# A change to a kernel

A Trainium2 kernel in raw Bass. Each change is traced through the code before it is run; then its result is given, and at the end why.

## The inputs

From the reference program:

~~~python
D_MODEL = 1024
BATCH = 1
SEQ = 128
DEPTH = 2
DEC_BATCH = 1
DEC_SEQ = 128
PAST_LEN = 128
GRID_W = 64
MA_HEADS = 4
MA_DK = 128
MA_DV = 128
MA_CHUNK = 64
NA_HEADS = 8
NA_DH = 64
NA_KR_MAX = 8
NA_KC = 16
NA_QB = 16
NA_KB = NA_QB + NA_KC
CTX_QBLOCK = 128
HG_HEADS = 4
HG_DK = 128
HG_DV = 128
HG_CHUNK = 32
BRANCH_W = 512
MA_W = MA_HEADS * MA_DK
NA_W = NA_HEADS * NA_DH
HG_W = HG_HEADS * HG_DK
N_GROUPS = 4
EXP_PER_GROUP = 4
N_EXPERTS = N_GROUPS * EXP_PER_GROUP
TOP_K_INNER = 2
D_EXPERT = 512
ROPE_BASE = 10000.0
LN_EPS = 1e-5
RMS_EPS = 1e-6
DEEPNORM_ALPHA = (2 * DEPTH) ** 0.25
DEEPNORM_BETA = (8 * DEPTH) ** -0.25
IN_SIZES = (MA_W, MA_W, MA_HEADS * MA_DV, MA_HEADS * MA_DV,
            MA_HEADS, MA_HEADS, MA_HEADS, MA_HEADS,
            NA_W, NA_W, NA_W,
            HG_W, HG_W, HG_W, HG_HEADS * HG_DV, HG_HEADS * HG_DV,
            D_MODEL, D_MODEL, D_MODEL)
N_IN = sum(IN_SIZES)
kernel_name = "hybrid_mlstm_natten_hgrn2_hmoe_diffusion_step"
~~~

The reference program's inputs, by name, type and shape:

~~~text
x_prompt: float32 [1, 128, 1024]
x_sample: float32 [1, 128, 1024]
c: float32 [1, 1024]
cache_na_k: float32 [1, 2, 8, 128, 64]
cache_na_v: float32 [1, 2, 8, 128, 64]
state_mlstm_C: float32 [1, 2, 2, 4, 128, 128]
state_mlstm_n: float32 [1, 2, 2, 4, 128]
state_mlstm_m: float32 [1, 2, 2, 4]
state_hgrn: float32 [1, 2, 2, 4, 128, 128]
c_ctx: float32 [1024]
w_mod: float32 [2, 1024, 6144]
b_mod: float32 [2, 6144]
w_in: float32 [2, 1024, 9232]
b_in: float32 [2, 9232]
mlstm_fbias: float32 [2, 2, 4]
hgrn_lb_logits: float32 [2, 2, 512]
na_rpb: float32 [2, 8, 15, 31]
w_branch: float32 [2, 3, 512, 1024]
w_out: float32 [2, 1024, 1024]
ln_g: float32 [2, 2, 1024]
ln_b: float32 [2, 2, 1024]
w_rg: float32 [2, 1024, 4]
w_re: float32 [2, 1024, 16]
w_e1: float32 [2, 16, 1024, 512]
w_e3: float32 [2, 16, 1024, 512]
w_e2: float32 [2, 16, 512, 1024]
~~~

## The kernel

This version passes the check below. Parts that the changes do not touch are left out, as marked.

~~~python
from contextlib import ExitStack
import numpy as np
import concourse.bass as bass
from concourse import mybir
F32 = mybir.dt.float32
U8 = mybir.dt.uint8
I32 = mybir.dt.int32
ALU = mybir.AluOpType
ACT = mybir.ActivationFunctionType
X = mybir.AxisListType.X
P = 128
D = 1024
DEPTH = 2
G = 2
KT = D // P
W = 512
HEADS = 4
DK = 128
NAH, NAD = 8, 64
# ... lines 20 to 23 left out
NEG = -1.0e30
TINY, LN_MAX = 1.0e-19, 1.0e19
# ... lines 26 to 34 left out
CAP = P // 2
# ... lines 36 to 39 left out
CF_F, CF_B, CQ, CI, AQ, AK, AV, AO, BQ, BK, BV, CG = range(12)
CHUNK_COL = [3600, 4112, 4624, 5136, 0, 512, 1024, 1536, 2064, 2576, 3088, 5648] + [6160 + W * j for j in range(6)]
GATES_COL = 2048
GATE_BUF = [CF_F, CF_B, CQ, CI, AQ, AK]
LEVELS = [64, 32, 16, 8, 4, 2, 1]
NL = len(LEVELS)
# ... lines 46 to 49 left out
SHIFT, SCALE, GATE = (0, 3), (1, 4), (2, 5)
def mod_row(vec, half_, g):
    return 2 * (2 * vec + half_) + g
# ... lines 53 to 57 left out
assert len(MOD_SLOT) == N_MOD
def fields(sizes):
    at, out = 0, {}
    for name, n in sizes:
        out[name] = (at, n)
# ... lines 63 to 78 stand in the diff
    T_ROUNDS += [("max", _g, 0), ("decay", _g, 0), ("turn", _g, 0), ("scores", _g, 0), ("read_f", _g, 0), ("read_b", _g, 0)]
    T_ROUNDS += [("state", 0, 0), ("norm_state", 0, 0)] if _g == 0 else [("inter_b", 1, 0)]
    T_ROUNDS += [("gate", _g, 0)]
for _g in range(G):
    T_ROUNDS += [("na_turn", _g, 0)] + [("na_cache", _g, 0)] * (_g == 1)
    for _p in range(2):
        T_ROUNDS += [("na_scores", _g, _p), ("na_probs", _g, _p), ("na_out", _g, _p)]
NH, NT = len(H_ROUNDS), len(T_ROUNDS)
# ... lines 87 to 93 stand in the diff
        q = max([q] + [ready_quarter(c, g) for c, g in needs(r)])
        at.append(q)
        q += 1 + SPARE.get(r[0], 0)
    return at
def h_needs(r):
    kind, g, _ = r
    return {"prep": [(CQ, g)], "out": [(CI, g)], "gate": [(CG, g)]}.get(kind, [])
def t_needs(r):
    kind, g, _ = r
    return {"turn": [(AK, g)], "read_f": [(AV, g)], "gate": [(AO, g)], "na_turn": [(BK, g)], "na_out": [(BV, g)]}.get(kind, [])
TURN_AT = QUARTERS - 4
LB_AT = 8
H_AT = plan(H_ROUNDS, 0, h_needs)
# ... lines 107 to 109 left out
def build(nc, dram, out):
    ctx = ExitStack()
    with ctx:
        def sb(name, shape, dt=F32):
            return ctx.enter_context(nc.sbuf_tensor(name, shape, dt))
        def sem(name):
            return ctx.enter_context(nc.semaphore(name))
# ... lines 117 to 123 stand in the diff
        ch = sb("ch", [P, G, 12, W])
        lb = sb("lb", [P, 2, W])
        scT = sb("scT", [P, KT, G])
        scZ = sb("scZ", [P, KT, ZC + MROWS])
        rows = sb("rows", [P, W])
        row_mem = nc.dram_tensor("row_mem", (DEPTH, MROWS * W), F32, kind="Internal").ap()
        mod = sb("mod", [P, 4, MROWS])
        hbuf = sb("hbuf", [P, 13 * W])
# ... lines 132 to 143 stand in the diff
        y = hbuf[:, 0:4 * W].rearrange("p (g n) -> p g n", g=G)
        lnb = hbuf[:, 4 * W:8 * W].rearrange("p (a n) -> p a n", a=2)
        gate_b = hbuf[:, 8 * W:12 * W].rearrange("p (a n) -> p a n", a=2 * G)
        lnt = hbuf[:, 12 * W:13 * W]
        row_sum = hbuf[0:MROWS, 12 * W:13 * W]
# ... lines 149 to 157 left out
        chf = ch[:, :, :, :].rearrange("p g c n -> p (g c n)")
# ... lines 159 to 161 left out
        lb_m = chf[:, 18 * W:20 * W].rearrange("p (d n) -> p d n", d=2)
# ... lines 163 to 213 left out
        psum = ctx.enter_context(nc.psum_tensor("psum", [P, 8, W], F32))
        PJ, EX, PP, T = 0, 2, 4, 6
        BRANCH = [AO, BQ, CG]
        TURNED = [T, PP, T]
        BR_BANK = [2, 0]
        SPREAD = [(6, 7), (3, 2)]
        def bank(b, n=1):
# ... lines 221 to 228 stand in the diff
            return ap.unsqueeze(2).to_broadcast([P, 4, n])
        def c_(name):
            a, n = CONST[name]
            return const[:, a:a + n]
        def l_(name):
            a, n = LDATA[name]
            return ldata[:, a:a + n]
        ident = c_("ident")
        ones = c_("ones").to_broadcast([P, P])
        level_mask = c_("level_mask").bitcast(U8).rearrange("p (i n) -> p i n", i=NL)
# ... lines 239 to 245 stand in the diff
        fold = c_("fold")
        rpb = l_("rpb").rearrange("p (a n) -> p a n", a=2)
        w_gates = l_("w_gates").rearrange("p (k n) -> p k n", k=KT)
        w_route = l_("w_route").rearrange("p (k n) -> p k n", k=KT)
        m0 = l_("m0").rearrange("p (d g h) -> p d g h", d=2, g=G)
# ... lines 251 to 256 left out
        slot_used = sem("slot_used")
        ln_loaded = sem("ln_loaded")
        silu_c = sem("silu_c")
        exp_c = sem("exp_c")
        lb_max = sem("lb_max")
# ... lines 262 to 267 stand in the diff
        xt_filled = sem("xt_filled")
        xt_read, xt_read_act = sem("xt_read"), sem("xt_read_act")
        mod_ready = sem("mod_ready")
        rows_summed = sem("rows_summed")
        rows_copied = sem("rows_copied")
        rows_stored = sem("rows_stored")
        proj_filled = sem("proj_filled")
        proj_read = sem("proj_read")
        sig_exp = sem("sig_exp")
        gates_ready = sem("gates_ready")
# ... lines 278 to 284 stand in the diff
        h_square = sem("h_square")
        t_half = sem("t_half")
        t_back = sem("t_back")
        br_turned = sem("br_turned")
        br_ready = sem("br_ready")
# ... lines 290 to 322 left out
        dve_tick, pool_tick, act_tick, pe_tick, sp_tick = (sem(f"{n}_tick") for n in ("dve", "pool", "act", "pe", "sp"))
# ... lines 324 to 326 left out
        hgrn_stored = sem("hgrn_stored")
        y_stored = sem("y_stored")
        N_STATE = 4 * 16
        class Chain:
            def __init__(self, eng, s, per, index=0):
                self.eng, self.s, self.per, self.index, self.n = eng, s, per, index, 0
            def __call__(self, ins, alone=None):
                self.n += 1
                ins.then_inc(self.s, 1)
                self.eng.wait_ge(self.s, self.index * self.per + self.n)
                if alone is not None:
                    self.eng.sem_inc(alone, 1)
            def close(self):
                assert self.n <= self.per, (self.s, self.n)
                if self.n < self.per:
                    self.eng.sem_inc(self.s, self.per - self.n)
# ... lines 343 to 351 left out
        def step(l, p, e):
            return l * STEPS + p * NE + (e + 1)
        def credit(eng, counts):
            for s, per in counts:
                eng.sem_inc(s, per)
# ... lines 357 to 359 left out
        def skip(eng, l, counts):
            for s, per in counts:
                eng.wait_ge(s, (l * PASSES + 1) * (NE * per) + per)
                eng.sem_inc(s, (PASSES - 1) * NE * per)
        def fullest_expert(eng, l):
            eng.wait_ge(fullest_ready, l + 1)
            eng.sem_inc(ticks[eng], 1)
# ... lines 367 to 375 left out
        N_HALF = {"forget": 2, "decay": 1, "gate": 1, "na_scores": 1}
        half_before = [sum(N_HALF.get(r[0], 0) for r in T_ROUNDS[:n]) for n in range(NT)]
        halves = sum(N_HALF.get(r[0], 0) for r in T_ROUNDS)
        def half(l, n, i=0):
            return l * halves + (half_before[n] + i + 1)
        def in_order(h_round, t_round, q):
            for n in range(NH):
                if H_AT[n] == q:
                    h_round(n)
            for n in range(NT):
                if T_AT[n] == q:
                    t_round(n)
        T_CHUNK = {(kind, g): c for g in range(G) for kind, c in (("turn", AK), ("read_f", AV), ("na_turn", BK), ("na_out", BV))}
# ... lines 389 to 395 stand in the diff
                sp.dma_start(ring[:, j, :], dram["stream"][l * SLOTS + i]).then_inc(slot_loaded[j], 16)
            def norm_and_gates(l, sub):
                r = mod_row(GATE[sub], 0, 0)
                sp.dma_start(lnb, dram["ln"][l * 2 + sub]).then_inc(ln_loaded, 16)
                sp.wait_ge(rows_stored, l * 16 + 16)
                sp.dma_start(gate_b.rearrange("p a n -> p (a n)"),
                             row_mem[l, r * W:(r + 2 * G) * W].unsqueeze(0).to_broadcast([P, 2 * G * W])).then_inc(ln_loaded, 16)
            with sp.Fori(0, DEPTH) as l:
                def small_data():
                    sp.dma_start(ldata[:, :BIG_LDATA], dram["ldata"][l, :, :BIG_LDATA]).then_inc(ldata_loaded, 16)
                    sp.dma_start(lb_e, dram["lb_logits"]).then_inc(ldata_loaded, 16)
                with sp.If(l > 0):
                    sp.wait_ge(ldata_free, l + 1)
                    sp.dma_start(l_("b_rows"), dram["ldata"][l, :, BIG_LDATA:]).then_inc(b_rows_loaded, 16)
                    small_data()
                for i in range(N_MOD + N_IN):
                    load(l, i, i % RING)
                    if i == RING - 1:
                        with sp.If(l < 1):
                            sp.dma_start(l_("b_rows"), dram["ldata"][l, :, BIG_LDATA:]).then_inc(b_rows_loaded, 16)
# ... lines 416 to 418 left out
                    if i in IN_SLOT:
                        c = IN_SLOT.index(i)
                        sp.wait_ge(proj_read, l * (2 * N_IN) + (2 * c + 2))
                        sp.dma_start(bias_ring[:, c % RING, :], dram["b_in"][l * N_IN + c]).then_inc(bias_loaded[c % RING], 16)
                for i in range(N_MOD + N_IN, FIRST_EXPERT_SLOT):
                    load(l, i, i % RING)
                    if i == N_MOD + N_IN:
                        sp.wait_ge(h_dve, l * NH + NH)
                        sp.wait_ge(h_act, l * NH + NH)
                        sp.wait_ge(h_pool, l * NH + NH)
# ... lines 429 to 438 left out
                def no_pass():
                    for j in range(3):
                        sp.wait_ge(slot_loaded[j], arrived_e(l, 1, -1))
                        sp.sem_inc(slot_loaded[j], (PASSES - 1) * 16 * NE)
# ... lines 443 to 450 left out
            sp.wait_ge(hgrn_stored, 16 * DEPTH)
        @block.tensor
        def _(pe):
            pe.sem_inc(slot_used, RING)
# ... lines 455 to 460 left out
            def turn(b, src):
                for j in range(4):
                    mm = pe.transpose(psum[:, b, j * P:(j + 1) * P], src[:, j * P:(j + 1) * P], ident)
                return mm
            def turn_x(l, sub, g, at):
                pe.wait_ge(x_ready, l * 4 + (2 * sub + g + 1))
                for b in range(2):
                    turn(at + b, x[:, g, b * W:(b + 1) * W]).then_inc(xt_filled, 1)
# ... lines 469 to 492 left out
            with pe.Fori(0, DEPTH) as l:
                def h_round(n):
                    kind, g, i = H_ROUNDS[n]
                    if n:
                        pe.wait_ge(h_act, l * NH + n)
                        pe.wait_ge(h_dve, l * NH + n)
                        pe.wait_ge(h_pool, l * NH + n)
                    if kind in ("prep", "silu", "gate"):
                        pe.sem_inc(h_pe, 1)
                    if kind == "turn":
                        turn(EX, ch[:, g, CQ, :])
                        turn(EX + 1, ch[:, g, CF_F, :])
                        turn(PP, ch[:, g, CF_B, :]).then_inc(h_pe, 1)
# ... lines 506 to 535 stand in the diff
                    if n:
                        pe.wait_ge(t_act, l * NT + n)
                        pe.wait_ge(t_dve, l * NT + n)
                        pe.wait_ge(t_pool, l * NT + n)
                    if (kind, g) in T_CHUNK:
                        pe.wait_ge(proj_read, proj(l, T_CHUNK[kind, g], g))
                    mm = None
                    tiles = [slice(h * P, (h + 1) * P) for h in range(HEADS)]
# ... lines 544 to 547 left out
                    if kind == "cumsum":
                        for d in range(2):
                            mm = pe.matmul(psum[:, T, d * 8:d * 8 + 8], tri[d], lf[:, d, :, :].rearrange("p g h -> p (g h)"),
                                           start=True, stop=True)
                    if kind in ("max", "decay"):
# ... lines 553 to 775 left out
                def no_pass():
                    pe.wait_ge(slot_used, used_e(l, 1, 0, -1))
                    pe.sem_inc(slot_used, (PASSES - 1) * 3 * NE)
                    skip(pe, l, PE_STEP)
                further_passes(pe, expert_pass(0), expert_pass, no_pass)
                pe.wait_ge(spread_added, step(l, PASSES, 0) * 4)
        @block.scalar
        def _(act):
# ... lines 784 to 786 left out
            act.activation(mod_scratch, scT[:, :, :], ACT.Exp, scale=-1.0).then_inc(exp_c, 1)
            def modulate(l, sub, g, at):
                act.wait_ge(mod_ready, l * 2 + (sub + 1))
                act.wait_ge(xt_filled, l * 8 + (4 * sub + 2 * g + 2))
                for j in range(4):
                    scale, shift = (mod[:, j, r:r + 1] for r in (mod_row(SCALE[sub], 1, g), mod_row(SHIFT[sub], 1, g)))
                    ins = act.activation(hT[:, 4 + j, g * P:(g + 1) * P], psum[:, at + 1, j * P:(j + 1) * P], ACT.Identity,
                                         scale=scale, bias=shift)
                ins.then_inc(xt_read_act, 1)
            with act.Fori(0, DEPTH) as l:
# ... lines 797 to 799 left out
                def h_round(n):
                    kind, g, i = H_ROUNDS[n]
                    act.wait_ge(h_pe, l * NH + (n + 1))
                    if kind == "prep":
                        act.wait_ge(proj_read, proj(l, CQ, g))
                        act.activation(hsig, ch[:, g, CF_F:CQ + 1, :].rearrange("p c n -> p (c n)"), ACT.Exp, scale=-1.0)\
                           .then_inc(h_exp, 1)
                        act.wait_ge(h_plus, l * (2 * G) + (g + 1))
                        link(act.activation(hsig, hsig, ACT.Ln))
# ... lines 809 to 828 stand in the diff
                    elif kind == "gate":
                        act.wait_ge(proj_read, proj(l, CG, g))
                        s = hbuf[:, 0:W]
                        act.activation(s, ch[:, g, CG, :], ACT.Exp, scale=-1.0).then_inc(h_exp, 1)
                        act.wait_ge(h_plus, l * (2 * G) + (G + g + 1))
                        link(act.activation(s, s, ACT.Ln))
                        act.activation(s, s, ACT.Exp, scale=-1.0).then_inc(h_act, 1)
                def t_round(n):
                    kind, g, i = T_ROUNDS[n]
                    act.wait_ge(t_pe, l * NT + (n + 1))
                    if kind == "gates":
                        act.activation(parts, psum[:, T, 0:G * P], ACT.Copy).then_inc(t_act, 1)
                    elif kind == "forget":
                        act.wait_ge(t_half, half(l, n, 0))
                        act.activation(fn, fn, ACT.Exp).then_inc(t_back, 1)
                        act.wait_ge(t_half, half(l, n, 1))
                        act.activation(fn, fn, ACT.Ln).then_inc(t_act, 1)
                    elif kind == "decay":
                        act.wait_ge(t_half, half(l, n))
                        act.wait_ge(t_pool, l * NT + n)
                        for d in range(2):
                            for h in range(HEADS):
                                hp = slice(h * P, (h + 1) * P)
# ... lines 852 to 855 left out
                        act.activation(ex[:, :, g, :], mt[:, :, g, :], ACT.Exp, scale=-1.0).then_inc(t_act, 1)
                    elif kind == "turn":
                        act.activation(kTa, bank(T + 1), ACT.Copy, scale=QSCALE).then_inc(t_act, 1)
                    elif kind == "state":
                        link(act.activation(em, bank(T, 2), ACT.Copy))
                        act.dma_start(out["C"][l].rearrange("d h k e -> k d h e"),
                                      em.rearrange("p d (h n) -> p d h n", h=HEADS)).then_inc(state_stored, 16)
                        act.sem_inc(t_act, 1)
                    elif kind == "norm_state":
# ... lines 865 to 869 left out
                        act.sem_inc(t_act, 1)
                    elif kind == "gate":
# ... lines 872 to 874 left out
                        act.activation(am, ch[:, g, AO, :], ACT.Exp, scale=-1.0).then_inc(t_back, 1)
                        act.wait_ge(t_half, half(l, n))
                        link(act.activation(am, am, ACT.Ln))
                        act.activation(am, am, ACT.Exp, scale=-1.0).then_inc(t_act, 1)
                    elif kind == "na_turn":
                        act.activation(na_qT, bank(T), ACT.Copy, scale=NSCALE).then_inc(t_act, 1)
                    elif kind == "na_scores":
                        act.wait_ge(t_half, half(l, n))
                        act.activation(tbuf[:, 0:(1 + g) * W], tbuf[:, 0:(1 + g) * W], ACT.Exp).then_inc(t_act, 1)
                    elif kind == "na_probs" and g == 1:
                        act.activation(na_pT[:, 1, :], bank(T + 1), ACT.Copy).then_inc(t_act, 1)
                    else:
                        act.sem_inc(t_act, 1)
# ... lines 888 to 955 left out
                def expert(p, e, last=False):
# ... lines 957 to 963 left out
                    act.activation(ehidT, psum[:, 5, 0:FE // 2], ACT.Copy).then_inc(hidT_ready, 1)
                    act.wait_ge(slot_used, used_e(l, p, e, 2))
                    act.activation(e_out, bank(5), ACT.Copy).then_inc(eout_ready, 1)
# ... lines 967 to 983 left out
        def _(dve):
            tt, ts, stt = dve.tensor_tensor, dve.tensor_scalar, dve.scalar_tensor_tensor
            dve.sem_inc(ldata_free, 1)
            dve.sem_inc(x_ready, G)
            dve.sem_inc(proj_read, 2 * RING)
# ... lines 989 to 991 left out
            dve.memset(scZ[:, :, :], 0.0).then_inc(dve_tick, 1)
            dve.wait_ge(exp_c, 1)
            ts(mod_scratch, mod_scratch, 1.0, None, ALU.add).then_inc(dve_tick, 1)
            dve.wait_ge(dve_tick, 2)
            dve.reciprocal(mod_scratch, mod_scratch).then_inc(dve_tick, 1)
            dve.wait_ge(dve_tick, 3)
            tt(scZ[:, :, ZC:ZC + G], scT[:, :, :], mod_scratch, ALU.mult).then_inc(silu_c, 1)
            with dve.Fori(0, DEPTH) as l:
# ... lines 1000 to 1002 left out
                tt(rows[:, :], bank(T), l_("b_rows"), ALU.add).then_inc(rows_added, 1)
# ... lines 1004 to 1009 left out
                def modulate(sub, g, at):
                    dve.wait_ge(xt_filled, l * 8 + (4 * sub + 2 * g + 1))
                    for j in range(4):
                        scale, shift = (mod[:, j, r:r + 1] for r in (mod_row(SCALE[sub], 0, g), mod_row(SHIFT[sub], 0, g)))
                        ins = ts(hT[:, j, g * P:(g + 1) * P], psum[:, at, j * P:(j + 1) * P], scale, shift, ALU.mult, ALU.add)
                    ins.then_inc(xt_read, 1)
                for g in range(G):
                    modulate(0, g, 2 * g)
                def h_round(n):
                    kind, g, i = H_ROUNDS[n]
                    dve.wait_ge(h_pe, l * NH + (n + 1))
                    if kind == "prep":
                        dve.wait_ge(h_exp, l * (3 * G) + (2 * g + 1))
# ... lines 1023 to 1049 stand in the diff
                        link(dve.tensor_reduce(h4, heads(att), X, ALU.add))
                        ts(h4, h4, 1.0 / DK, RMS_EPS, ALU.mult, ALU.add).then_inc(h_square, 1)
                        dve.wait_ge(h_act, l * NH + (n + 1))
                        tt(heads(o_norm[:, g, :]), heads(o_sb), over_cols(h4b), ALU.mult).then_inc(h_dve, 1)
                    elif kind == "gate":
                        s = hbuf[:, 0:W]
                        dve.wait_ge(h_exp, l * (3 * G) + (2 * G + g + 1))
                        ts(s, s, 1.0, LN_MAX, ALU.add, ALU.min).then_inc(h_plus, 1)
                        dve.wait_ge(h_act, l * NH + (n + 1))
                        link(tt(s, s, ch[:, g, CG, :], ALU.mult))
                        tt(ch[:, g, CG, :], s, o_norm[:, g, :], ALU.mult).then_inc(h_dve, 1)
                def t_round(n):
                    kind, g, i = T_ROUNDS[n]
                    dve.wait_ge(t_pe, l * NT + (n + 1))
                    if kind == "forget":
                        z = psum[:, T, 0:32].rearrange("p (g d t h) -> p d g t h", g=G, d=2, t=2)
                        b = l_("b_gates").rearrange("p (d t h) -> p d t h", d=2, t=2)
# ... lines 1067 to 1077 left out
                        tt(lf, fz, fn, ALU.subtract).then_inc(t_dve, 1)
                    elif kind == "cumsum":
                        flat = [v.rearrange("p d g h -> p (d g h)") for v in (bc, ig)]
                        link(dve.tensor_copy(flat[0], psum[:, T, 0:16]))
                        tt(flat[1], flat[1], flat[0], ALU.subtract).then_inc(t_dve, 1)
# ... lines 1083 to 1087 left out
                    elif kind == "decay":
                        for d in range(2):
                            ins = tt(heads(em[:, d, :]), over_heads(mask[1 - d]), heads(bank(T + d)), ALU.subtract)
                            if g == 0:
                                last = (P - 1) * (1 - d)
                                ins = tt(ws[:, d, :], ig[:, d, g, :], heads(bank(T + d))[:, :, last], ALU.subtract)
                        ins.then_inc(t_half, 1)
                        dve.wait_ge(t_act, l * NT + (n + 1))
                        dve.sem_inc(t_dve, 1)
                    elif kind == "turn":
                        dve.tensor_copy(qTa, bank(T)).then_inc(t_dve, 1)
                    elif kind == "scores":
                        for d in range(2):
                            ins = tt(em[:, d, :], em[:, d, :], bank(T), ALU.mult)
                        ins.then_inc(t_dve, 1)
# ... lines 1103 to 1117 left out
                    elif kind in ("read_b", "inter_b"):
                        terms = [(T, rr[:, 1, :])] + [(T + 1, wi[:, 0, 1, :])] * g if kind == "read_b" else [(T, wi[:, 1, 1, :])]
                        for j, (b, s) in enumerate(terms):
                            link(tt(heads(am), heads(bank(b)), over_cols(s), ALU.mult))
                            ins = tt(hs, hs, am, ALU.add)
# ... lines 1123 to 1198 left out
                def finish(sub, g):
                    dve.wait_ge(ln_loaded, l * 64 + (32 * sub + 32))
                    for hf in range(2):
                        if sub == 0:
# ... lines 1203 to 1206 left out
                            src = bank(2 * hf + g)
                        else:
                            src = y_moe[:, g, hf * W:(hf + 1) * W]
# ... lines 1210 to 1265 left out
                def pick(n, e):
                    for g in range(G):
                        ins = ts(e_pick[:, g, :], c_("iota"), rank[:, g, bass.ds(e, 1)], None, ALU.is_equal)
                    ins.then_inc(pick_ready, 1)
                def select(n, e):
                    for g in range(G):
                        ins = ts(e_sel[:, g, :].rearrange("p (a n) -> p a n", a=2), c_("iota").unsqueeze(1).to_broadcast([P, 2, CAP]),
# ... lines 1273 to 1278 left out
                def silu(n):
# ... lines 1280 to 1302 left out
                def expert_pass(p):
# ... lines 1304 to 1310 left out
                    dve.sem_inc(dve_tick, 1)
# ... lines 1312 to 1320 left out
                def no_pass():
                    dve.sem_inc(rank_moved, PASSES - 1)
                    skip(dve, l, DVE_STEP)
                further_passes(dve, expert_pass(0), next_pass, no_pass)
                dve.wait_ge(spread_added, step(l, PASSES, 0) * 4)
# ... lines 1326 to 1330 left out
        def _(pool):
            tt = pool.tensor_tensor
            pool.wait_ge(start_loaded, 48)
            with pool.Fori(0, DEPTH) as l:
                link = Chain(pool, pool_chain, 64, l)
                pool.wait_ge(ldata_loaded, l * 32 + 32)
# ... lines 1337 to 1366 stand in the diff
                    for d in range(2):
                        ins = tt(heads(dg[:, d, :]), over_heads(ident), over_cols(v[:, d, g, :]), ALU.mult)
                    return ins
                def t_round(n):
# ... lines 1371 to 1376 left out
                    elif kind == "max":
                        pool.wait_ge(t_dve, l * NT + (n + 1))
                        tt(mt[:, :, g, :], bc[:, :, g, :], mx[:, :, g, :], ALU.add)
                        tt(wi[:, :, g, :], m0[:, :, g, :], mx[:, :, g, :], ALU.subtract)
                        diagonal(mx, g).then_inc(t_pool, 1)
                    elif kind == "decay" and g == 1:
# ... lines 1383 to 1385 left out
                        for c in (AQ, AK):
                            v = ch[:, 1, c, :]
                            tt(heads(am), heads(v), over_heads(c_("cos")), ALU.mult)
                            for b in range(2):
                                ins = tt(halves_(hs)[:, :, :, b, :], halves_(v)[:, :, :, 1 - b, :],
                                         sin[:, :, b, :].unsqueeze(1).to_broadcast([P, 4, 2, 32]), ALU.mult)
                            link(ins)
                            ins = tt(v, am, hs, ALU.add)
                            if c == AQ:
                                link(ins)
                        ins.then_inc(t_pool, 1)
                    elif kind == "read_b" and g == 0:
                        pool.sem_inc(pool_tick, 1)
                        link(pool.tensor_scalar(ws, ws, QSCALE, None, ALU.mult))
                        for d in range(2):
                            ins = tt(heads(dg[:, d, :]), heads(ch[:, 0, AK, :]), over_cols(ws[:, d, :]), ALU.mult)
                        ins.then_inc(t_pool, 1)
                    else:
                        pool.sem_inc(t_pool, 1)
                def lower_bounds():
                    assert DEPTH == 2
                    pool.wait_ge(lb_top, l + 1)
                    for j in range(DEPTH):
                        ins = tt(lb_e[:, :, j, :], lb_e[:, :, j, :], lb_m, ALU.subtract)
                    ins.then_inc(lb_max, 1)
                    pool.wait_ge(lb_exp, l * 2 + 1)
# ... lines 1412 to 1418 stand in the diff
                    in_order(h_round, t_round, q)
                    c, g = q // 4, (q // 2) % 2
                    if q % 2 and c >= 12:
                        pool.wait_ge(sig_exp, l * 12 + ((c - 12) * 2 + g + 1))
                        pool.sem_inc(pool_tick, 1)
                        pool.tensor_scalar(sig, sig, 1.0, LN_MAX, ALU.add, ALU.min).then_inc(sig_plus, 1)
                link.close()
def constants():
    i = np.arange(P)
    c = np.zeros((P, N_CONST), np.float32)
    def put(name, v):
        a, n = CONST[name]
        c[:, a:a + n] = np.asarray(v, np.float32).reshape(P, n)
    row, col = i[:, None], i[None, :]
    put("ident", row == col)
# ... lines 1434 to 1473 left out
def kernel(**inputs):
# ... lines 1475 to 1488 left out
    for l in range(DEPTH):
        for c in range(N_MOD):
            stream[l, MOD_SLOT[c]] = tiles(v["w_mod"][l][:, c * W:(c + 1) * W], KT)
        for c in range(N_IN):
            cols = slice(CHUNK_COL[c], CHUNK_COL[c] + W)
# ... lines 1494 to 1503 left out
        def put(name, a):
            at, n = LDATA[name]
# ... lines 1506 to 1508 left out
        bias = v["na_rpb"][l].reshape(NAH, -1)[:, np.maximum(where, 0)]
        bias = np.where(where[None] >= 0, bias, np.float32(NEG))
# ... lines 1511 to 1525 left out
        past = np.zeros((P, DEPTH), np.float32)
# ... lines 1527 to 1531 left out
    const = constants()
    arrays = {
# ... lines 1534 to 1542 left out
    arrays = {f"in_{k}": np.ascontiguousarray(a) for k, a in arrays.items()}
# ... lines 1544 to 1546 left out
    dram = {k[3:]: nc.dram_tensor(k, a.shape, mybir.dt.from_np(a.dtype), kind="ExternalInput").ap() for k, a in arrays.items()}
# ... lines 1548 to 1553 left out
~~~

## The check

Each version is built for the chip and then run in the instruction-level simulator with its race detector on. The run must end, and the outputs must be finite and agree with the reference within bounds. A version can fail by a data race, a semaphore race, a deadlock, NaN or inf, wrong values, a read of memory that it has not written, or a refusal by the build. The simulator fills memory that was never written with NaN and refuses most reads of bytes that still belong to an earlier tile.

## Change 1, to the kernel above

~~~diff
--- before.py
+++ after.py
@@ -63,16 +63,18 @@
         at += n
     return out, at
 CONST, N_CONST = fields([("ident", P), ("tri_f", P), ("tri_b", P), ("rest_f", P), ("rest_b", P),
-                         ("below", P), ("above", P), ("level_f", NL * P), ("level_b", NL * P),
+                         ("below", P), ("above", P),
                          ("cos", P), ("sin", P), ("iota", CAP), ("fold", MROWS), ("ones", 1), ("first", 4),
-                         ("level_mask", NL * P // 4)])
+                         ("level_mask", NL * P // 4), ("level_f", NL * P), ("level_b", NL * P)])
+CONST_USED = CONST["level_f"][0]
 LDATA, N_LDATA = fields([("C0", 2 * W), ("S0", 2 * W), ("rpb", 2 * W), ("ck", W), ("cv", W), ("w_gates", KT * MROWS),
                          ("w_route", KT * MROWS), ("b_gates", 16), ("fbias", 8), ("n0", 8), ("m0", 16),
                          ("past", DEPTH), ("b_rows", W)])
 BIG_LDATA = LDATA["b_rows"][0]
 H_ROUNDS = []
 for _g in range(G):
-    H_ROUNDS += [("prep", _g, 0), ("silu", _g, 0), ("turn", _g, 0)] + [("level", _g, i) for i in range(NL + 1)] + [("out", _g, 0)]
+    H_ROUNDS += [("prep", _g, 0), ("silu", _g, 0), ("turn", _g, 0)] + [("level", _g, i) for i in range(NL + 1)]
+    H_ROUNDS += [("keys", _g, 0)] * (_g == 0) + [("out", _g, 0)]
 H_ROUNDS += [("gate", 0, 0), ("gate", 1, 0)]
 T_ROUNDS = [("gates", 0, 0), ("forget", 0, 0), ("cumsum", 0, 0)]
 for _g in range(G):
@@ -87,7 +89,7 @@
 QUARTERS = 4 * N_IN
 def ready_quarter(chunk, g):
     return 4 * chunk + 2 * g + 2
-SPARE = {"prep": 2, "silu": 3, "state": 1, "norm_state": 2}
+SPARE = {"prep": 2, "silu": 1, "state": 1, "norm_state": 2}
 def plan(rounds, first, needs):
     at, q = [], first
     for r in rounds:
@@ -117,7 +119,7 @@
         ring = sb("ring", [P, RING, SLOT])
         bias_ring = sb("bias_ring", [P, RING, W])
         fullest = sb("fullest", [P, 1], I32)
-        const = sb("const", [P, N_CONST])
+        const = sb("const", [P, CONST_USED])
         ldata = sb("ldata", [P, N_LDATA])
         x = sb("x", [P, G, D])
         hT = sb("hT", [P, KT, G * P])
@@ -132,12 +134,15 @@
         o_norm = sb("o_norm", [P, G, W])
         tbuf = sb("tbuf", [P, 8 * W])
         sm = sb("sm", [P, 640])
-        log_f = hbuf[:, 0:2 * W].rearrange("p (d n) -> p d n", d=2)
-        k_T = hbuf[:, 2 * W:4 * W].rearrange("p (d n) -> p d n", d=2)
-        decay = hbuf[:, 4 * W:6 * W].rearrange("p (d n) -> p d n", d=2)
-        q_dec = hbuf[:, 6 * W:8 * W].rearrange("p (d n) -> p d n", d=2)
-        k_dec = hbuf[:, 8 * W:10 * W].rearrange("p (d n) -> p d n", d=2)
-        q_T = hbuf[:, 10 * W:11 * W]
+        qk = hbuf[:, 0:4 * W].rearrange("p (a n) -> p a n", a=4)
+        K_F, Q_B, Q_F, K_B = range(4)
+        h_tmp = hbuf[:, 0:2 * W].rearrange("p (d n) -> p d n", d=2)
+        h_sig = hbuf[:, 4 * W:6 * W].rearrange("p (d n) -> p d n", d=2)
+        q_T = hbuf[:, 4 * W:5 * W]
+        k_sum = hbuf[:, 5 * W:6 * W]
+        f_T = hbuf[:, 7 * W:9 * W].rearrange("p (d n) -> p d n", d=2)
+        k_tok = f_T
+        h_state = hbuf[:, 9 * W:11 * W].rearrange("p (d n) -> p d n", d=2)
         att = hbuf[:, 11 * W:12 * W]
         o_sb = hbuf[:, 12 * W:13 * W]
         hsig = hbuf[:, 4 * W:7 * W]
@@ -221,8 +226,18 @@
             return psum[:, b, :] if n == 1 else psum[:, b:b + n, :]
         def heads(ap):
             return ap.rearrange("p (h n) -> p h n", h=HEADS)
-        def half_blocks(ap, i, side):
-            return ap.rearrange("p (m s n) -> p m s n", s=2, n=LEVELS[i])[:, :, side, :]
+        def crossing(first, second, h, half):
+            base, step = qk[:, first, h * P:(h + 1) * P], (second - first) * W + half
+            return bass.AP(base.tensor, base.offset, [base.ap[0], [2 * half, P // (2 * half)], [step, 2], [1, half]])
+        def totals(half):
+            if half == 1:
+                return f_T
+            at = 9 * W + 2 * (W - 2 * W // half)
+            return hbuf[:, at:at + 2 * W // half].rearrange("p (d n) -> p d n", d=2)
+        def widen(engine, arrays, half, side):
+            v = qk[:, arrays, :].rearrange("p d (m s n) -> p d m s n", s=2, n=half)[:, :, :, side, :]
+            other = totals(half).rearrange("p d (m s) -> p d m s", s=2)[:, :, :, 1 - side]
+            return engine.tensor_tensor(v, v, other.unsqueeze(3).to_broadcast([P, 2, W // (2 * half), half]), ALU.mult)
         def over_heads(ap):
             return ap.unsqueeze(1).to_broadcast([P, HEADS, P])
         def over_cols(ap, n=P):
@@ -239,7 +254,6 @@
         tri = [c_("tri_f"), c_("tri_b")]
         rest = [c_("rest_f"), c_("rest_b")]
         mask = [c_("below"), c_("above")]
-        level = [c_("level_f").rearrange("p (i n) -> p i n", i=NL), c_("level_b").rearrange("p (i n) -> p i n", i=NL)]
         C0 = l_("C0").rearrange("p (d h n) -> p d h n", d=2, h=HEADS)
         S0 = l_("S0").rearrange("p (d h n) -> p d h n", d=2, h=HEADS)
         sig = l_("b_rows")
@@ -262,6 +276,7 @@
         lb_exp = sem("lb_exp")
         lb_top = sem("lb_top")
         lb_sum = sem("lb_sum")
+        lb_ready = sem("lb_ready")
         rows_added = sem("rows_added")
         cols_filled = sem("cols_filled")
         x_ready = sem("x_ready")
@@ -278,7 +293,6 @@
         sig_plus = sem("sig_plus")
         h_pe, h_act, h_dve, h_pool = sem("h_pe"), sem("h_act"), sem("h_dve"), sem("h_pool")
         t_pe, t_act, t_dve, t_pool = sem("t_pe"), sem("t_act"), sem("t_dve"), sem("t_pool")
-        h_scores = sem("h_scores")
         h_exp = sem("h_exp")
         h_plus = sem("h_plus")
         h_forget = sem("h_forget")
@@ -389,7 +403,7 @@
         block = ctx.enter_context(nc.Block())
         @block.sync
         def _(sp):
-            for dst, src in ((const[:, :], dram["const"]), (x[:, :, :], dram["x"]), (scT[:, :, :], dram["c_cols"])):
+            for dst, src in ((const[:, :], dram["const"][:, :CONST_USED]), (x[:, :, :], dram["x"]), (scT[:, :, :], dram["c_cols"])):
                 sp.dma_start(dst, src).then_inc(start_loaded, 16)
             def load(l, i, j):
                 sp.wait_ge(slot_used, l * USES + (i + 1))
@@ -506,30 +520,26 @@
                     if kind == "level":
                         for h in range(HEADS):
                             hp = slice(h * P, (h + 1) * P)
-                            mm = pe.matmul(psum[:, PP, hp], k_dec[:, 0, hp], q_dec[:, 0, hp] if i else q_T[:, hp],
-                                           start=True, stop=True)
-                        mm.then_inc(h_scores, 1)
-                        for d in range(2):
-                            if i == NL and g == 0:
-                                mm = pe.matmul(bank(EX + d), rest[d], log_f[:, d, :], start=True, stop=True)
-                                continue
-                            for h in range(HEADS):
-                                mm = pe.matmul(psum[:, EX + d, h * P:(h + 1) * P], log_f[:, d, h * P:(h + 1) * P],
-                                               level[d][:, i, :] if i < NL else tri[d], start=True, stop=True)
+                            half_ = 1 << (i - 1) if i else 0
+                            mm = pe.matmul(psum[:, PP, hp], crossing(K_F, K_B, h, half_) if i else k_sum[:, hp],
+                                           crossing(Q_B, Q_F, h, half_) if i else q_T[:, hp], start=True, stop=True)
                         mm.then_inc(h_pe, 1)
+                    if kind == "keys":
+                        turn(EX, qk[:, K_F, :])
+                        turn(EX + 1, qk[:, K_B, :]).then_inc(h_pe, 1)
                     if kind == "out":
                         pe.wait_ge(proj_read, proj(l, CI, g))
                         if g == 0:
                             for d in range(2):
                                 for h in range(HEADS):
                                     hp = slice(h * P, (h + 1) * P)
-                                    pe.matmul(psum[:, EX + d, hp], k_dec[:, d, hp], ch[:, g, CI, hp], start=True, stop=True)
+                                    pe.matmul(psum[:, EX + d, hp], k_tok[:, d, hp], ch[:, g, CI, hp], start=True, stop=True)
                         for h in range(HEADS):
                             hp = slice(h * P, (h + 1) * P)
                             mm = pe.matmul(psum[:, PP, hp], att[:, hp], ch[:, g, CI, hp], start=True, stop=(g == 0))
                             if g == 1:
                                 for d in range(2):
-                                    mm = pe.matmul(psum[:, PP, hp], q_dec[:, d, hp], S0[:, d, h, :], start=False, stop=(d == 1))
+                                    mm = pe.matmul(psum[:, PP, hp], qk[:, (Q_F, Q_B)[d], hp], S0[:, d, h, :], start=False, stop=(d == 1))
                         mm.then_inc(h_pe, 1)
                 def t_round(n):
                     kind, g, i = T_ROUNDS[n]
@@ -809,20 +819,19 @@
                         act.activation(hsig, hsig, ACT.Exp, scale=-1.0).then_inc(h_exp, 1)
                         act.sem_inc(h_act, 1)
                     elif kind == "silu":
-                        act.wait_ge(h_forget, l * G + (g + 1))
-                        act.activation(log_f, k_dec, ACT.Ln).then_inc(h_act, 1)
+                        act.sem_inc(h_act, 1)
                     elif kind == "turn":
-                        if g == 1:
-                            act.wait_ge(hgrn_stored, l * 16 + 16)
-                        act.activation(k_T[:, 0, :], bank(EX + 1), ACT.Copy)
-                        act.activation(k_T[:, 1, :], bank(PP), ACT.Copy).then_inc(h_act, 1)
+                        act.activation(f_T, bank(EX + 1, 2), ACT.Copy).then_inc(h_forget, 1)
+                        act.activation(qk[:, K_F::3, :], bank(EX + 1, 2), ACT.Copy, scale=-1.0, bias=1.0).then_inc(h_act, 1)
                     elif kind == "level":
-                        act.activation(decay, bank(EX, 2), ACT.Exp).then_inc(h_act, 1)
+                        act.sem_inc(h_act, 1)
+                    elif kind == "keys":
+                        act.activation(k_tok, bank(EX, 2), ACT.Copy).then_inc(h_act, 1)
                     elif kind == "out":
                         if g == 0:
-                            link(act.activation(k_T, bank(EX, 2), ACT.Copy))
+                            link(act.activation(h_state, bank(EX, 2), ACT.Copy))
                             act.dma_start(out["hgrn"][l].rearrange("d h k e -> k d h e"),
-                                          k_T.rearrange("p d (h n) -> p d h n", h=HEADS)).then_inc(hgrn_stored, 16)
+                                          h_state.rearrange("p d (h n) -> p d h n", h=HEADS)).then_inc(hgrn_stored, 16)
                         act.wait_ge(h_square, l * G + (g + 1))
                         link(act.activation(h4b, h4, ACT.Ln))
                         act.activation(h4b, h4b, ACT.Exp, scale=-0.5).then_inc(h_act, 1)
@@ -1023,27 +1032,25 @@
                         ts(hsig, hsig, 1.0, LN_MAX, ALU.add, ALU.min).then_inc(h_plus, 1)
                         dve.sem_inc(h_dve, 1)
                     elif kind == "silu":
+                        if g == 0:
+                            dve.wait_ge(lb_ready, l + 1)
                         dve.wait_ge(h_exp, l * (3 * G) + (2 * g + 2))
+                        link(stt(out=h_tmp, in0=h_sig, scalar=1.0, in1=lb[:, :, :], op0=ALU.subtract, op1=ALU.mult))
+                        stt(out=ch[:, g, CF_F:CF_B + 1, :], in0=h_sig, scalar=TINY, in1=h_tmp, op0=ALU.max, op1=ALU.subtract)
                         tt(ch[:, g, CQ, :], ch[:, g, CQ, :], hsig[:, 2 * W:3 * W], ALU.mult).then_inc(h_dve, 1)
                     elif kind == "turn":
-                        dve.tensor_copy(q_T, bank(EX)).then_inc(h_dve, 1)
+                        dve.tensor_copy(q_T, bank(EX))
+                        dve.wait_ge(h_forget, l * G + (g + 1))
+                        tt(qk[:, Q_B, :], bank(EX), f_T[:, 1, :], ALU.mult)
+                        tt(qk[:, Q_F, :], bank(EX), f_T[:, 0, :], ALU.mult).then_inc(h_dve, 1)
                     elif kind == "level":
-                        dve.wait_ge(h_scores, l * (G * (NL + 1)) + (g * (NL + 1) + i + 1))
                         if i == 0:
-                            link(tt(heads(att), heads(bank(PP)), over_heads(ident), ALU.mult))
+                            tt(heads(att), heads(bank(PP)), over_heads(ident), ALU.mult).then_inc(h_dve, 1)
                         else:
-                            dve.sem_inc(dve_tick, 1)
-                            link(dve.copy_predicated(heads(att), over_heads(level_mask[:, i - 1, :]), heads(bank(PP))))
-                        dve.wait_ge(h_act, l * NH + (n + 1))
-                        if i < NL:
-                            for side in range(2):
-                                ins = tt(half_blocks(q_dec[:, 0, :], i, side), half_blocks(q_T, i, side),
-                                         half_blocks(decay[:, 1 - side, :], i, side), ALU.mult)
-                            ins.then_inc(h_dve, 1)
-                        elif g == 1:
-                            tt(q_dec, decay, q_T.unsqueeze(1).to_broadcast([P, 2, W]), ALU.mult).then_inc(h_dve, 1)
-                        else:
-                            dve.sem_inc(h_dve, 1)
+                            widen(dve, slice(Q_F, K_B + 1), 1 << (i - 1), 1)
+                            dve.copy_predicated(heads(att), over_heads(level_mask[:, NL - i, :]), heads(bank(PP))).then_inc(h_dve, 1)
+                    elif kind == "keys":
+                        dve.sem_inc(h_dve, 1)
                     elif kind == "out":
                         link(dve.tensor_copy(o_sb, bank(PP)))
                         link(tt(att, o_sb, o_sb, ALU.mult))
@@ -1337,30 +1344,18 @@
                 def h_round(n):
                     kind, g, i = H_ROUNDS[n]
                     pool.wait_ge(h_pe, l * NH + (n + 1))
-                    if kind == "prep":
-                        pool.wait_ge(h_exp, l * (3 * G) + (2 * g + 2))
-                        s, t = decay, k_dec
-                        link(tt(t, s, lb[:, :, :], ALU.mult))
-                        link(tt(s, s, t, ALU.subtract))
-                        link(tt(s, s, lb[:, :, :], ALU.add), pool_tick)
-                        pool.tensor_scalar(ch[:, g, CF_F:CF_B + 1, :], s, -1.0, 1.0, ALU.mult, ALU.add)
-                        pool.tensor_scalar(t, s, TINY, None, ALU.max).then_inc(h_forget, 1)
-                        pool.wait_ge(h_forget, l * G + (g + 1))
-                        pool.sem_inc(h_pool, 1)
-                    elif kind == "turn":
+                    if kind == "turn":
                         pool.wait_ge(h_act, l * NH + (n + 1))
-                        tt(k_dec[:, 0, :], k_T[:, 0, :], k_T[:, 1, :], ALU.add).then_inc(h_pool, 1)
-                    elif kind == "level":
-                        pool.wait_ge(h_act, l * NH + (n + 1))
+                        tt(k_sum, qk[:, K_F, :], qk[:, K_B, :], ALU.add).then_inc(h_pool, 1)
+                    elif kind == "level" and i:
+                        half_ = 1 << (i - 1)
+                        if (g, i) == (1, 1):
+                            pool.wait_ge(hgrn_stored, l * 16 + 16)
+                        ins = widen(pool, slice(K_F, Q_B + 1), half_, 0)
                         if i < NL:
-                            for side in range(2):
-                                ins = tt(half_blocks(k_dec[:, 0, :], i, side), half_blocks(k_T[:, side, :], i, side),
-                                         half_blocks(decay[:, side, :], i, side), ALU.mult)
-                            ins.then_inc(h_pool, 1)
-                        elif g == 0:
-                            tt(k_dec, ch[:, 0, CF_F:CF_B + 1, :], decay, ALU.mult).then_inc(h_pool, 1)
-                        else:
-                            pool.sem_inc(h_pool, 1)
+                            pairs = totals(half_).rearrange("p d (m s) -> p d m s", s=2)
+                            ins = tt(totals(2 * half_), pairs[:, :, :, 0], pairs[:, :, :, 1], ALU.mult)
+                        ins.then_inc(h_pool, 1)
                     else:
                         pool.sem_inc(h_pool, 1)
                 def diagonal(v, g):
@@ -1412,7 +1407,7 @@
                     tt(lb_m, lb_e[:, :, 0, :], lb_e[:, :, 1, :], ALU.add).then_inc(lb_sum, 1)
                     pool.wait_ge(lb_exp, l * 2 + 2)
                     link(tt(lb_m, lb_m, lb_e[:, :, 1, :], ALU.mult), pool_tick)
-                    link(pool.tensor_scalar(lb[:, :, :], lb_m, l_("past")[:, 1:2], None, ALU.mult))
+                    link(pool.tensor_scalar(lb[:, :, :], lb_m, l_("past")[:, 1:2], None, ALU.mult), lb_ready)
                 for q in range(QUARTERS):
                     if q == LB_AT:
                         lower_bounds()
~~~

### Trace

1. The hunks in order.
- CONST: level_f and level_b move to the end; CONST_USED cuts the SBUF copy and its DMA.
- H_ROUNDS gains ("keys",0,0); SPARE["silu"] goes 3→1.
- hbuf is remapped, in units of W: qk 0-4, h_tmp 0-2, h_sig and q_T/k_sum 4-6, f_T=k_tok 7-9, h_state 9-11.
- half_blocks gives way to crossing, totals and widen; `level` goes.
- Semaphore lb_ready is added and h_scores dropped.
- PE: level matmuls, keys transposes and out operands change.
- ACT: silu, turn, level, keys and out change. DVE: silu, turn, level and keys change. Pool: prep goes; turn and level change; lower_bounds increments lb_ready.

2. Constants. `CONST_USED = CONST["level_f"][0]` is a start column, and every field other than level_f and level_b now lies below it. Does anything printed still read a dropped column? `level = [...]` was the printed reader and is removed; level_mask is now before the cut. constants() fills by name, and both DMA sides are [P, CONST_USED]. SBUF use shrinks.

3. Plan. prep g0 needs CQ: 4*2+2=10, so prep is at 10, silu 13, turn 15, levels 16-23, keys 24, out 25. For g1: prep 26, silu 29, turn 31, levels 32-39, out 40. Gates are at 46 and 48. Under the old SPARE, turn g0 was at 17, so every round is earlier or equal. Chunk 12 reuses CF_F from quarter 48, after turn g1 at 31. NH is 27, with each engine counting once per round, as step 4 checks.

4. Counts per round. PE: prep/silu/gate sem_inc; turn, level, keys and out each one then_inc. ACT: prep, silu, level by sem_inc; turn, keys by then_inc; out and gate on the last Exp. DVE: each branch has one, keys by sem_inc. Pool: turn and level with i>0 one then_inc, all else the final sem_inc. At i=7, `if i < NL` is false, so `ins` is the widen and still increments. All are 1.

5. Silu. `dve.wait_ge(lb_ready, l + 1)` is new, because the lb read moved off Pool. The writer is `link(pool.tensor_scalar(lb...), lb_ready)`: the Chain waits for its own completion, then increments, once per layer. Could it deadlock? Pool reaches lower_bounds at q=8 and DVE silu is at 13; printed waits there need lb_top and lb_exp, whose issuers sit in omitted lines. Their order is unchanged and the new wait stands at a later quarter.
The removed Pool wait on h_exp 2g+2 lives on at the DVE. Values: h_tmp=(s-1)*lb; out=max(s,TINY)-h_tmp = s+lb-s*lb, the old f. h_tmp is linked before its read. hsig third part 6W:7W is separate from h_tmp.

6. Turn. PE puts q in bank 2, f forward in 3, f backward in 4. `bank(EX + 1, 2)` is banks 3-4 for ACT, while DVE reads bank 2 only. PSUM collides per bank and quadrant, as the Trainium skill's PSUM page says, and these differ. f_T's write increments h_forget to l*2+g+1, which is the DVE's wait before reading f_T. `qk[:, K_F::3, :]` is slots 0 and 3, giving 1-f through scale=-1, bias=1. The ScalarE page gives func(scale*in+bias) with immediate scale and bias; a builder limit on Copy with a bias is not stated. Pool's k_sum waits h_act n+1, so K_F and K_B are done. q_T (4W) and k_sum (5W) overwrite sigmoid values already consumed, ordered by h_dve through h_pe.

7. Are the crossing operands right? For i=1, half=1: dims [2,64],[3W+1,2],[1,1] on K_F give K_F at even positions and K_B at odd; Q_B/Q_F use step W+1. An even key meets an odd query as K_F·Q_F, an odd key meets an even query as K_B·Q_B. For i=4, half=8: [16,8],[3W+8,2],[1,8], 128 elements. For i=7: [128,1],[..+64,2],[1,64]. Highest index is 3W+511, inside qk. The partition dim is base.ap[0] and three free dims fit the 4-D operand that the SBUF page describes. Masks: NL-i gives 6 for half 1 and 0 for half 64, matching LEVELS.

8. Decays. Q_F starts as q·f, so the pair (t-1,t) gets f_t. After each level, Pool multiplies K_F and Q_B in first halves by second-half totals (d 0 forward, d 1 backward); DVE multiplies Q_F and K_B in second halves by first-half totals. slice(2,4) is Q_F then K_B, matching d 0 and 1. At the end K_F holds the product after s and K_B the product before s: the state weights. Q_F and Q_B hold the weights for S0, and out picks `(Q_F, Q_B)[d]`.

9. Totals storage. totals(2): 9W, width W. totals(4): 10W, width W/2. totals(64): 11W-W/16, width W/32, ending before att at 11W. Round i writes totals(2*half) and only round i+1 reads it; at i=1 f_T is read. No total is read before written.

10. Level races. PE reads qk before its h_pe increment; the widens wait on h_pe. DVE writes slots 2-3, Pool slots 0-1; both only read totals(half), and Pool's new total is other bytes. The next PE round waits h_act, h_dve and h_pool. DVE's copy_predicated reads bank 4 and writes att, neither touched by the preceding widen. The removed `dve.sem_inc(dve_tick, 1)` sat between waits and copy_predicated; now the widen stands there. The removed h_scores wait is replaced by h_pe, incremented on the same matmuls.

11. Keys and out. Transposes go to banks 2 and 3 after level 7; ACT copies them to k_tok, f_T's last read being i=1. PE out waits h_act, then overwrites banks 2-3. h_state overwrites dead totals. Does g1 overwrite h_state under the store? The first g1 write into 9W:11W is totals(2) in (1,1), after `pool.wait_ge(hgrn_stored, l * 16 + 16)`. The removed ACT wait protected k_T, which is no longer the DMA source. Later gate_b loads wait h_pool at NH, after that same wait.

12. Chains: DVE, ACT and Pool lose more links than they gain, so `n <= per` holds and close() pads.

13. Weighing: no printed line shows an unordered access or a wrong weight. The riskiest access is Pool's totals(2) in g1 over the DMA's source, closed by the hgrn_stored wait. What remains is the builder's view of the strided matmul operands and of Copy with bias. The forecast is a pass.

Verdict before the run: it passes the check (chance of passing: 80 in 100).

### Result

The version was refused by the build.

~~~text
AssertionError: matmul: the stationary operand (lhsT) lowers to [[6656, 128], [2, 64], [1537, 2]], which must be a [K, M] pattern with exactly one free dimension (got 3 dims including the partition dim); slice or rearrange lhsT so its free dims merge (the compiler back end: "RHS AP can only have one free dimension")
  line 466, in build: @block.tensor
  line 635, in _: in_order(h_round, t_round, q)
  line 398, in in_order: h_round(n)
  line 524, in h_round: mm = pe.matmul(psum[:, PP, hp], crossing(K_F, K_B, h, half_) if i else k_sum[:, hp],
~~~

## Trying a fix

The build refuses lhsT, the first `crossing(...)` of the `level` matmul. `[6656, 128]` is the partition dim, 13*W = 6656 elements per row of `hbuf`. `[2, 64]` is the pair walk at i = 1, where `half_` is 1, and `[1537, 2]` is the hop from K_F to K_B, (3 - 0)*512 + 1. Two free dims with those steps cannot merge, and a stationary operand may have one. Step 7 of the trace judged the pattern only by the 4-D operand limit. The repair must keep each key paired with its query side while lhsT stays a plain row. The query's side alone settles the key array: second halves need K_F with Q_F, first halves K_B with Q_B. So two matmuls per head, each writing its own query columns, supply every masked score without a staging copy. Every other changed matmul shown has a contiguous lhsT.

~~~diff
--- before.py
+++ after.py
@@ -227,7 +227,6 @@
         def heads(ap):
             return ap.rearrange("p (h n) -> p h n", h=HEADS)
-        def crossing(first, second, h, half):
-            base, step = qk[:, first, h * P:(h + 1) * P], (second - first) * W + half
-            return bass.AP(base.tensor, base.offset, [base.ap[0], [2 * half, P // (2 * half)], [step, 2], [1, half]])
+        def one_side(v, half, side):
+            return v.rearrange("p (m s n) -> p m s n", s=2, n=half)[:, :, side, :]
         def totals(half):
             if half == 1:
@@ -521,7 +520,11 @@
                         for h in range(HEADS):
                             hp = slice(h * P, (h + 1) * P)
-                            half_ = 1 << (i - 1) if i else 0
-                            mm = pe.matmul(psum[:, PP, hp], crossing(K_F, K_B, h, half_) if i else k_sum[:, hp],
-                                           crossing(Q_B, Q_F, h, half_) if i else q_T[:, hp], start=True, stop=True)
+                            if i == 0:
+                                mm = pe.matmul(psum[:, PP, hp], k_sum[:, hp], q_T[:, hp], start=True, stop=True)
+                                continue
+                            half_ = 1 << (i - 1)
+                            for side, keys, queries in ((0, K_B, Q_B), (1, K_F, Q_F)):
+                                mm = pe.matmul(one_side(psum[:, PP, hp], half_, side), qk[:, keys, hp],
+                                               one_side(qk[:, queries, hp], half_, side), start=True, stop=True)
                         mm.then_inc(h_pe, 1)
                     if kind == "keys":
~~~

Each lhsT is now 128 adjacent columns. The two outputs split the 128 query columns, so both may use start=True, and `copy_predicated` finds the whole bank slice written. Extra products in unmasked-out places stay finite and are never copied. The last matmul still carries the one h_pe increment, so counts hold. The risks are the strided PSUM output and faults in the ACT, DVE and Pool blocks that the refusal hid, such as Copy with a bias. A pass is likelier than not. Chance of passing: 80 in 100.

The patched version passed the check.

The run confirms the patched version within the check; it was not run on a chip. The patch cures the fault: each lhsT is a plain slice, and strided PSUM outputs built. It gives up the single matmul per head on levels above 0: there are now two, each for half of the query columns, so the number of products per head is the same as in the refused version. "Step 7 of the trace judged the pattern only by the 4-D operand limit" is false: it also checked pairing and "Highest index". The words "Extra products in unmasked-out places" are wrong too: the extra products that are never copied stand in the masked-out places, since `copy_predicated` copies where the mask is set.

## Why change 1 failed

The message gives the rule that decides the case: lhsT must be a [K, M] pattern with exactly one free dimension. After unit dims are dropped, two dims merge only where the outer step equals the inner step times the inner count. No level above 0 met that: even at half=64 the free dims were [1600, 2] and [1, 64], where a merge needs an outer step of 64. Before the change the level matmuls took the plain slices `k_dec[:, 0, hp]` and `log_f[:, d, h * P:(h + 1) * P]` as stationary operands.

On a chip. The build refuses this version, so no program exists and nothing reaches a chip.

The trace in hindsight. Step 7 went wrong. It accepted the crossing pattern with "three free dims fit the 4-D operand that the SBUF page describes". That page describes the general tensor layout of an operand; the step took it as enough for a matmul's stationary operand and asked nothing of lhsT apart from rhs. The printed code did show a sign: the stationary operands that the change replaced were plain slices, and a two-array gather in that place was new.

Step 13 named the builder's view of "the strided matmul operands" as open, then forecast a pass. Its other open point, Copy with bias, is settled by the run of the patched version, which keeps that line and passes.

Step 12 is wrong on one point: the printed hunks leave the number of links on ACT unchanged; DVE and Pool lose more than they gain. Its conclusion still holds. No second fault showed.

To carry over. When a change feeds a matmul a new access pattern, hand-built or made by slicing and rearranging, write out the stationary operand's free dims after dropping unit ones, and check that they merge into a single one; the moving operand in this case was allowed more.
